# A change to a kernel

A Trainium2 kernel in raw Bass. Each change is traced through the code before it is run; then its result is given, and at the end why.

## The inputs

From the reference program:

~~~python
D_MODEL = 1024
BATCH = 1
SEQ = 512
DEPTH = 2
DEC_BATCH = 8
DEC_SEQ = 16
PAST_LEN = 256
CHUNK = 64
MIX_WIDTH = D_MODEL
RET_WIDTH = MIX_WIDTH // 2
CONV_WIDTH = MIX_WIDTH - RET_WIDTH
N_RET_HEADS = 4
RET_HEAD_DIM = RET_WIDTH // N_RET_HEADS
CONV_K = 3
D_FF = 4 * D_MODEL
ROPE_BASE = 10000.0
RMS_EPS = 1e-6
GN_EPS = 1e-5
IN_COLS = 4 * RET_WIDTH + 3 * CONV_WIDTH
SPLITS = [RET_WIDTH, 2 * RET_WIDTH, 3 * RET_WIDTH, 4 * RET_WIDTH,
          4 * RET_WIDTH + CONV_WIDTH, 4 * RET_WIDTH + 2 * CONV_WIDTH]
kernel_name = "hymba_retention_shortconv_stream_step"
_drawn_inputs = setup_inputs
def setup_inputs(seed: int = 0) -> dict:
    key = jax.random.key(seed)
    ks = jax.random.split(key, 13)
    f32 = jnp.float32
    nrm = jax.random.normal
    return {
        "x_prompt": nrm(ks[0], (BATCH, SEQ, D_MODEL), f32),
        "x_sample": nrm(ks[1], (DEC_BATCH, DEC_SEQ, D_MODEL), f32),
        "state_ret": 0.1 * nrm(ks[2], (DEPTH, DEC_BATCH, N_RET_HEADS, RET_HEAD_DIM, RET_HEAD_DIM), f32),
        "state_conv": nrm(ks[3], (DEPTH, DEC_BATCH, CONV_K - 1, CONV_WIDTH), f32),
        "ln1_w": 1.0 + 0.02 * nrm(ks[4], (DEPTH, D_MODEL), f32),
        "w_in": nrm(ks[5], (DEPTH, D_MODEL, IN_COLS), f32) * D_MODEL ** -0.5,
        "conv_w": nrm(ks[6], (DEPTH, CONV_WIDTH, CONV_K), f32) * CONV_K ** -0.5,
        "ret_norm_w": 1.0 + 0.02 * nrm(ks[7], (DEPTH, RET_WIDTH), f32),
        "w_out": nrm(ks[8], (DEPTH, MIX_WIDTH, D_MODEL), f32) * MIX_WIDTH ** -0.5,
        "ln2_w": 1.0 + 0.02 * nrm(ks[9], (DEPTH, D_MODEL), f32),
        "w_mlp_up": nrm(ks[10], (DEPTH, D_MODEL, D_FF), f32) * D_MODEL ** -0.5,
        "w_mlp_down": nrm(ks[11], (DEPTH, D_FF, D_MODEL), f32) * D_FF ** -0.5,
        "ln_f_w": 1.0 + 0.02 * nrm(ks[12], (D_MODEL,), f32),
    }
def setup_inputs(seed=0):
    import zlib
    import numpy as np
    out = dict(_drawn_inputs(seed))
    spreads = {}
    factors = {'ret_norm_w': 5.777, 'ln_f_w': 8.339, 'ln2_w': 3.457}
    for name, (base, spread) in spreads.items():
        noise = np.random.default_rng([zlib.crc32(name.encode()), seed]).standard_normal(out[name].shape)
        drawn = base * np.exp(spread * noise) if base else spread * noise
        out[name] = __import__('jax').numpy.asarray(drawn.astype(out[name].dtype))
    for name, factor in factors.items():
        out[name] = (out[name] * factor).astype(out[name].dtype)
    return out
~~~

## The kernel

This version passes the check below. Parts that the changes do not touch are left out, as marked.

~~~python
import math
import numpy as np
import concourse.bass as bass
from concourse import mybir
from contextlib import ExitStack
DEPTH, D, TOK, SEQ, NB, NS = 2, 1024, 640, 512, 8, 16
P = 128
NT = TOK // P
SAMPLE = NT - 1
KT = D // P
H, HD, RW, CW = 4, 128, 512, 512
FT = CW // P
HALF = TOK // 2
NBLK = 4 * D // 1024
# ... lines 15 to 18 left out
ORDER = [SAMPLE, 0, 1, 2, 3]
# ... lines 20 to 65 left out
B11, B21, SUM_1112, SUM_111222, SUM_1222, B22, SUM_ALL = range(PRODUCTS)
SAMPLE_PARTS = [1, 0, 2]
SAMPLE_PART = {B11: 0, B21: 1, SUM_1222: 0, B22: 2}
QUADS = 2 * NBLK + 2
# ... lines 70 to 85 left out
def mlp_steps():
    out = []
    for b in range(OUT, NBLK):
        for i in range(PRODUCTS):
            out += [("up", b, i, h) for h in range(2)]
        for i in range(PRODUCTS):
            if i in (SUM_1222, B22):
                out.append(("down sample", b, i))
            out += [("down", b, i, h, pair) for h in range(2) for pair in range(2)]
            if i in (B11, B21):
                out.append(("down sample", b, i))
# ... lines 97 to 99 left out
def half_used(item, h):
# ... lines 101 to 104 left out
    return STEP["down sample", b, i] if i in (B11, B21) else STEP["down", b, i, h, 1]
X_ADDS = ([(B11, p) for p in range(2)] + [(B21, "sample")]
          + [(i, p) for i in (B21, SUM_1112, SUM_111222, SUM_1222) for p in range(2)] + [(B22, "sample")]
          + [(i, p) for i in (B22, SUM_ALL) for p in range(2)])
def x_adds_to(b, i, which):
    return (b + 1) * len(X_ADDS) + X_ADDS.index((i, which)) + 1
# ... lines 111 to 121 left out
def program(nc, x_p, x_s, state_ret, state_conv, norm_rows, ln2_w, w_in, conv_w, ret_w, w_out, w_up, w_down,
# ... lines 123 to 127 left out
    with ctx:
        KB = 1024
        at = [(nc.sbuf_base + 31) // 32 * 32]
# ... lines 131 to 140 left out
        x_wide = place("x", [P, NT, D + 2], f32)
        x, x_eps = x_wide[:, :, 0:D], x_wide[:, :, 0:D + 1]
        def x_left(t):
            first = t * (D + 2)
            return x_wide[:].rearrange("p t c -> p (t c)")[:, first - 1:first + D // 2]
# ... lines 146 to 167 left out
        squares_out = place("squares_out", [P, 2, D + 2], f32, inner_at)
# ... lines 169 to 188 left out
        xn_wide = place("xn", [P, 2, D + 2], f32, temp_at)
        xn = xn_wide[:, :, 0:D]
# ... lines 191 to 205 left out
        squares_2 = place("squares_2", [P, 2, D + 2], f32, norm_at + 20 * KB)
# ... lines 207 to 225 left out
        norm_row = place("norm_row", [P, D], f32)
# ... lines 227 to 231 left out
        right_sums = place("right_sums", [P, 2], f32)
        y_right = place("y_right", [P, 2, D // 2], f32, norm_at)
# ... lines 234 to 238 left out
        minus_half, plus_half = halves_of[:, 0:H], halves_of[:, H:]
# ... lines 240 to 303 left out
            def at(self, layer, n):
                assert not isinstance(n, int) or n + self.start > 0
                return layer * self.per_layer + (n + self.start)
# ... lines 307 to 312 left out
        norm_row_in = Signal("norm_row_in", 32)
# ... lines 314 to 320 left out
        step_done = Signal("step_done", len(STEPS), start=1)
# ... lines 322 to 336 left out
        product_copied = Signal("product_copied", (NBLK + 1) * len(COPIES))
        hidden_summed = Signal("hidden_summed", (NBLK + 1) * len(C_SUMS))
        hidden_mixed = Signal("hidden_mixed", 2 * (NBLK + 1))
        last_relu = Signal("last_relu", 2 * NBLK)
        quarter_relu = Signal("quarter_relu", 3 * NBLK)
        hidden_ready = Signal("hidden_ready", 5 * NBLK)
        mid_hi = Signal("mid_hi", 3 * (NBLK + 1))
        mid_lo = Signal("mid_lo", 3 * (NBLK + 1))
        mid_diff = Signal("mid_diff", NBLK + 1)
        a_diff = Signal("a_diff", len(DIFFS) * (NBLK + 1))
        a_hi = Signal("a_hi", PRODUCTS * (NBLK + 1))
        a_lo = Signal("a_lo", PRODUCTS * (NBLK + 1))
        x_added = Signal("x_added", (NBLK + 1) * len(X_ADDS), start=1)
# ... lines 350 to 383 left out
        right_root = ctx.enter_context(nc.semaphore("right_root"))
        tile_weighted = ctx.enter_context(nc.semaphore("tile_weighted"))
        tile_scaled = ctx.enter_context(nc.semaphore("tile_scaled"))
        right_squares = ctx.enter_context(nc.semaphore("right_squares"))
        right_weighted = ctx.enter_context(nc.semaphore("right_weighted"))
# ... lines 389 to 403 left out
        def settle(eng):
            eng.sem_inc(waits_passed, 1)
        @block.sync
        def _(sp):
# ... lines 408 to 411 left out
            def refill(layer, quad, products):
                for i in products:
                    sp.wait_ge(half_lo.sem, half_lo.at(layer, 2 * ((quad - 1) * PRODUCTS + i) + 2))
                    settle(sp)
                    load_quarter(layer, quad, {B21: "11", SUM_1222: "12", B22: "21", SUM_ALL: "22"}[i])
            def load_unit(layer, chunk, half, src, index):
                if chunk is not None:
                    sp.wait_ge(w_lo_ready.sem, w_lo_ready.at(layer, made(chunk - 1, half)))
                    settle(sp)
# ... lines 421 to 423 left out
            def load_norm_row(table, index):
                sp.dma_start(norm_row[:], table[bass.ds(index, 1), :].to_broadcast([P, D])).then_inc(
                    norm_row_in.sem, 16)
# ... lines 427 to 435 left out
            sp.dma_start(norm_row[:], norm_rows[0:1, :].to_broadcast([P, D])).then_inc(norm_row_in.sem, 16)
# ... lines 437 to 445 left out
            for layer in range(DEPTH):
# ... lines 447 to 450 left out
                settle(sp)
# ... lines 452 to 467 left out
                settle(sp)
# ... lines 469 to 480 left out
                settle(sp)
# ... lines 482 to 484 left out
                settle(sp)
# ... lines 486 to 496 left out
                sp.wait_ge(step_done.sem, step_done.at(layer, STEP["up", NBLK - 1, SUM_ALL, 1] + 1))
                settle(sp)
                if layer < DEPTH - 1:
                    next_layer = nc.s_assert_within(
                        layer + 1, 0, DEPTH - 1,
                        skip_runtime_bounds_check_because="the branch is taken for layer < DEPTH - 1 only")
# ... lines 503 to 505 left out
                settle(sp)
                for i in range(2):
                    sp.wait_ge(state_out[i].sem, state_out[i].at(layer, 32))
                    settle(sp)
            for p in range(NT):
# ... lines 511 to 513 left out
                else:
                    sp.wait_ge(xn_ready.sem, xn_ready.at(DEPTH, p + (p < 2)))
# ... lines 516 to 518 left out
                else:
                    sp.dma_start(dst[:, 0:D // 2], x[:, t, 0:D // 2]).then_inc(y_out, 16)
                if p == 3:
                    sp.wait_ge(right_scaled, 1)
                    sp.dma_start(dst[:, D // 2:], y_right[:, 0]).then_inc(y_out, 16)
            sp.wait_ge(y_out, 16 * (NT + 2))
        @block.tensor
        def _(pe):
# ... lines 527 to 556 left out
            def turn(layer, what):
# ... lines 558 to 579 left out
                if kind == "past":
                    pe.wait_ge(past_in.sem, past_in.at(layer, 16))
                    settle(pe)
# ... lines 583 to 640 left out
            for layer in range(DEPTH):
# ... lines 642 to 712 left out
                def wait_banks(b, i, h):
# ... lines 714 to 722 left out
                    elif i == B11:
                        pe.wait_ge(x_added.sem, x_added.at(layer, x_adds_to(b - 1, B22, ("sample", 1)[h])))
                    elif i == B21:
                        pe.wait_ge(x_added.sem, x_added.at(layer, x_adds_to(b - 1, (SUM_ALL, B21)[h], 1)))
# ... lines 727 to 779 left out
                def down(b):
                    for i in range(PRODUCTS):
                        if i == SUM_1222:
                            pe.wait_ge(x_added.sem, x_added.at(layer, x_adds_to(b, B21, "sample")))
                        if i in (SUM_1222, B22):
                            down_sample(b, i)
                        for h in range(2):
                            for pair in range(2):
                                if h == 0:
# ... lines 789 to 803 left out
                                    else:
                                        read = {SUM_111222: B11, SUM_1222: SUM_111222, B22: SUM_1112,
                                                SUM_ALL: SUM_1222}[i]
                                        pe.wait_ge(x_added.sem, x_added.at(layer, x_adds_to(b, read, pair)))
# ... lines 808 to 810 left out
                                if b == NBLK - 1 and i == SUM_ALL and (h, pair) == (0, 0):
                                    pe.wait_ge(x_added.sem, x_added.at(layer, x_adds_to(b, B21, 1)))
                                    if layer < DEPTH - 1:
# ... lines 814 to 847 left out
                for b in range(NBLK):
# ... lines 849 to 851 left out
        def _(act):
# ... lines 853 to 864 left out
            def square(layer, base, p, tile):
# ... lines 866 to 869 left out
                nc.scalar.activation((squares_2 if base else xn_wide)[:, p % 2, 0:D + 1], x_eps[:, tile], ACT.Square,
                                     scale=MEAN, accum_out=sums[:, p:p + 1]).then_inc(squares.sem, 1)
# ... lines 872 to 912 left out
            def square1(layer, p):
                act.wait_ge(x_in[ORDER[p]], 16)
                act.wait_ge(x_added.sem, x_added.at(layer, 0))
# ... lines 916 to 936 left out
            for layer in range(DEPTH):
# ... lines 938 to 952 left out
                    act.wait_ge(small_done.sem, small_done.at(layer, SMALL["S", 0] + 1))
# ... lines 954 to 1081 left out
                def out_square(p):
                    done = [(B22, "sample"), (B22, 0), (B22, 1), (SUM_ALL, 0), (SUM_ALL, 1)][p]
                    act.wait_ge(x_added.sem, x_added.at(layer, x_adds_to(OUT, *done)))
                    square(layer, NT, p, ORDER[p])
                def square_hidden(b, hh, of, scale):
# ... lines 1087 to 1089 left out
                    nc.scalar.activation(hh, hh, ACT.Square).then_inc(hidden_ready.sem, 1)
                def last_half(b, h):
# ... lines 1092 to 1095 left out
                    nc.scalar.activation(hh, hh, ACT.Square).then_inc(hidden_ready.sem, 1)
                def mid_hi_of(b, n):
# ... lines 1098 to 1103 left out
                    if b != OUT:
                        product = {0: SUM_1222, 1: B21, 2: B22}[n]
                        act.wait_ge(step_done.sem, step_done.at(layer, STEP["down sample", b - 1, product] + 1))
# ... lines 1107 to 1166 left out
                        square_hidden(b, up11, B21, 1.0)
                        copy_product(b, SUM_111222, 1)
                        in_diff_hi_of(3)
                        weight_half(item + 5, 0)
                    else:
                        weight_half(item + 1, 1)
                        weight_half(item + 2, 0)
                        copy_product(b, B11, 0)
                        weight_half(item + 2, 1)
                        copy_product(b, B11, 1)
                        weight_half(item + 3, 0)
                        weight_half(item + 3, 1)
                        square_hidden(b, up11, B21, 1.0)
                        copy_product(b, SUM_1112, 0)
                        weight_half(item + 4, 0)
                        copy_product(b, SUM_1112, 1)
                        weight_half(item + 4, 1)
                        copy_product(b, SUM_111222, 0)
                        weight_half(item + 5, 0)
                        copy_product(b, SUM_111222, 1)
                    weight_half(item + 5, 1)
                    a_item_hi(b, B11)
                    weight_half(item + 6, 0)
                    weight_half(item + 6, 1)
                    weight_half(item + 7, 0)
                    square_hidden(b, up22, SUM_1222, -1.0)
                    weight_half(item + 7, 1)
                    square_hidden(b, up12, B22, -1.0)
                    last_half(b, 0)
                    a_item_hi(b, B21)
                    weight_half(item + 8, 0)
                def down(b):
                    item = down_item(b, 0)
                    if b != OUT:
                        last_half(b, 1)
                        mid_hi_of(b, 1)
                        mid_hi_of(b, 0)
                    weight_half(item + 1, 1)
                    a_item_hi(b, SUM_1112)
                    weight_half(item + 2, 0)
                    weight_half(item + 2, 1)
                    a_item_hi(b, SUM_111222)
                    mid_hi_of(b, 2)
                    weight_half(item + 3, 0)
                    weight_half(item + 3, 1)
                    weight_half(item + 4, 0)
                    weight_half(item + 4, 1)
                    a_item_hi(b, SUM_1222)
                    weight_half(item + 5, 0)
                    weight_half(item + 5, 1)
                    a_item_hi(b, B22)
                    weight_half(item + 6, 0)
                    weight_half(item + 6, 1)
                    a_item_hi(b, SUM_ALL)
                    if b == OUT:
                        out_square(0)
                        weight_half(item + 7, 0)
                        out_square(1)
                        out_square(2)
                        for p in range(3):
                            read_tile(p)
                        weight_half(item + 7, 1)
                    elif b < NBLK - 1:
                        weight_half(item + 7, 0)
                        weight_half(item + 7, 1)
                        weight_half(item + 8, 0)
                a_item_hi(OUT, B11)
                weight_half(PRODUCTS, 0)
                first_tap(2)
                weight_half(PRODUCTS, 1)
                first_tap(3)
                read_turn(layer, ("tail",))
                a_item_hi(OUT, B21)
                weight_half(PRODUCTS + 1, 0)
                mid_hi_of(OUT, 1)
                mid_hi_of(OUT, 0)
                down(OUT)
                for b in range(NBLK):
                    up(b)
                    down(b)
# ... lines 1247 to 1252 stand in the diff
                    for c in range(2):
                        read_turn(layer + 1, ("n1", 0, c))
                    act.wait_ge(x_added.sem, x_added.at(layer, x_adds_to(NBLK - 1, B22, 1)))
                    square(layer + 1, 0, 2, ORDER[2])
                    act.wait_ge(half_lo.sem, half_lo.at(layer, 2 * ITEMS))
                    split_first(layer + 1, 1)
                    for c in range(2):
                        read_turn(layer + 1, ("n1", 1, c))
            act.wait_ge(x_added.sem, x_added.at(DEPTH - 1, x_adds_to(NBLK - 1, B22, 1)))
# ... lines 1262 to 1271 stand in the diff
            xx = x[:, ORDER[2]]
            nc.scalar.activation(xx, xx, ACT.Copy, scale=rstd[:, 2:3]).then_inc(tile_scaled, 1)
            act.wait_ge(tile_scaled, 1)
            for p in (3, 4):
                act.wait_ge(x_added.sem, x_added.at(DEPTH - 1, x_adds_to(NBLK - 1, SUM_ALL, p - 3)))
                act.wait_ge(right_root, p - 2)
                nc.scalar.activation(squares_out[:, 0, 0:D // 2 + 1] if p == 3 else squares_out[:, 1, 0:D // 2 + 1], x_left(ORDER[p]),
                                     ACT.Square, scale=MEAN, accum_out=sums[:, p:p + 1]).then_inc(squares.sem, 1)
            for p in (3, 4):
                act.wait_ge(rstd_ready.sem, rstd_ready.at(DEPTH, p + 1))
                act.wait_ge(right_weighted, p - 2)
                nc.scalar.activation(y_right[:, p - 3], y_right[:, p - 3], ACT.Copy, scale=rstd[:, p:p + 1]
                                     ).then_inc(right_scaled, 1)
            t = ORDER[4]
            act.wait_ge(right_scaled, 2)
            act.dma_start(y_p[0, t * P:(t + 1) * P, D // 2:], y_right[:, 1]).then_inc(y_out, 16)
        @block.gpsimd
        def _(pool):
            nc.gpsimd.memset(minus_half, -0.5).then_inc(half_ready, 1)
            nc.gpsimd.memset(plus_half, 0.5).then_inc(half_ready, 1)
            nc.gpsimd.memset(x_wide[:, :, D:D + 1], math.sqrt(D * LN_EPS)).then_inc(half_ready, 1)
            pool.wait_ge(half_ready, 3)
            eps_n, turn_of = [0], [0]
            def rstd_of(out, tmp, src, scale, eps, done):
                settle(pool)
                nc.gpsimd.tensor_scalar(tmp, src, scale, eps, ALU.mult, ALU.add).then_inc(eps_step.sem, 1)
                eps_n[0] += 1
                pool.wait_ge(eps_step.sem, eps_step.at(turn_of[0], eps_n[0]))
                nc.gpsimd.tensor_tensor(out, tmp, minus_half[:, 0:tmp.shape[1]], ALU.pow).then_inc(done.sem, 1)
            def row_rstd(layer, base, p):
                pool.wait_ge(squares.sem, squares.at(layer, base + p + 1))
                settle(pool)
                nc.gpsimd.tensor_tensor(rstd[:, p:p + 1], sums[:, p:p + 1], minus_half[:, 0:1], ALU.pow
                                        ).then_inc(rstd_ready.sem, 1)
            def rotate(layer, stage, p, dst, done):
                pool.wait_ge(vector_read.sem, vector_read.at(layer, MIX_VECTOR.index(GROUP[stage, p]) + 1))
                a = dst.rearrange("p (h c f) -> p h c f", h=H, c=2)
                b = rope_tmp[:].rearrange("p (h c f) -> p h c f", h=H, c=2)
                nc.gpsimd.tensor_tensor(a[:, :, 0], a[:, :, 0], b[:, :, 1], ALU.subtract)
                nc.gpsimd.tensor_tensor(a[:, :, 1], a[:, :, 1], b[:, :, 0], ALU.add).then_inc(done.sem, 1)
            def decay_k(layer, p):
                if p == 0:
                    pool.wait_ge(consts_in, 16)
                pool.wait_ge(turned.sem, turned.at(layer, TURN["k", p] + 1))
                kk = k_rot[:, ORDER[p]].rearrange("p (h f) -> p h f", h=H)
                nc.gpsimd.tensor_tensor(kk, kk, k_decay[:, int(p == 0)].unsqueeze(2).to_broadcast([P, H, HD]),
                                        ALU.mult).then_inc(k_decayed.sem, 1)
            def spread_q(layer, h):
                pool.wait_ge(turn_read.sem, turn_read.at(layer, TURN["q", 0] + 1))
                if h == 0:
                    pool.wait_ge(spread_zero.sem, spread_zero.at(layer, 1))
                else:
                    pool.wait_ge(small_done.sem, small_done.at(layer, SMALL["so", h - 1] + 1))
                settle(pool)
                ins = nc.gpsimd.tensor_copy(diagonal_blocks(q_spread), sample_cols(qT_s[:, h]))
                ins.then_inc(q_spread_ready.sem, 1)
            def spread_v(layer, h):
                if h >= 1:
                    pool.wait_ge(small_done.sem, small_done.at(layer, SMALL["sb", h - 1] + 1))
                vv = v[:, SAMPLE, h * HD:(h + 1) * HD]
                nc.gpsimd.tensor_tensor(v_spread[:], vv.unsqueeze(1).to_broadcast([P, NB, HD]),
                                        stream_of.unsqueeze(2).to_broadcast([P, NB, HD]), ALU.mult
                                        ).then_inc(v_spread_ready.sem, 1)
            def diagonal_blocks(t):
                a = t[:].rearrange("p b t -> p (b t)")
                a = a[:, 0:NB * (P + NS)] if NB * (P + NS) <= NB * P else a
                return bass.AP(tensor=a.tensor, offset=a.offset, ap=[list(a.ap[0]), [P + NS, NB], [1, NS]])
            def finish_o(layer, p):
                pool.wait_ge(o_normed.sem, o_normed.at(layer, STAT[p] + 1))
                if STAT[p] == 0:
                    pool.wait_ge(layer_rows_in.sem, layer_rows_in.at(layer, 32))
                oo = o[:, ORDER[p]]
                nc.gpsimd.tensor_tensor(oo, oo, ret_row[:], ALU.mult).then_inc(o_scaled.sem, 1)
            def group_norm(layer, p):
                pool.wait_ge(group_stats.sem, group_stats.at(layer, STAT[p] + 1))
                rstd_of(group_rstd[:], group_var[:], group_mv[:, :, 1], 1.0, GN_EPS, group_rstd_ready)
# ... lines 1348 to 1353 stand in the diff
                eps_n[0], turn_of[0] = 0, layer
                pool.wait_ge(step_done.sem, step_done.at(layer, 0))
                settle(pool)
                nc.gpsimd.memset(q_spread[:], 0.0).then_inc(spread_zero.sem, 1)
                for p in range(NT):
                    if 2 < p + 2 < NT:
                        row_rstd(layer, 0, p + 2)
                    rotate(layer, "K", p, k_rot[:, ORDER[p]], k_rotated)
                for p in range(NT):
                    decay_k(layer, p)
                pool.wait_ge(scalar_read.sem, scalar_read.at(layer, 1))
                spread_v(layer, 0)
                for p in range(NT):
                    if p == 2:
                        spread_q(layer, 0)
                    if p == 4:
                        serve_streams(layer, 1)
                    rotate(layer, "Q", p, q_rot[:, p % 2], q_rotated)
                serve_streams(layer, 2)
                group_norm(layer, 1)
                finish_o(layer, 1)
                serve_streams(layer, 3)
                for p in (2, 3, 0, 4):
                    group_norm(layer, p)
                    finish_o(layer, p)
                def add_onto(quad, onto, name, done):
                    settle(pool)
                    pool.dma_start(raws[:, slot_of(quad, onto)], quad_weights(layer, quad, name),
                                   accum_op=ALU.add).then_inc(done.sem, 16)
                def add_half(h):
                    quad, i = BY_DMA
                    pool.wait_ge(half_lo.sem, half_lo.at(layer, 2 * (quad * PRODUCTS + B11) + h + 1))
                    settle(pool)
                    pool.dma_start(raw_half(quad, "11", h), quad_weights(layer, quad, "12")[:, :, h * 256:(h + 1) * 256],
                                   accum_op=ALU.add).then_inc(first_summed[h].sem, 16)
                for quad in range(QUADS):
                    if quad == BY_DMA[0]:
                        slot = slot_of(quad, "12")
                        pool.wait_ge(slot_in[slot].sem, slot_in[slot].at(layer, 16 * (quad + 1)))
                    else:
                        pool.wait_ge(weights_summed.sem, weights_summed.at(layer, sums_to(quad, SUM_1112, 1)))
                    add_onto(quad, "12", "22", onto_12)
                    pool.wait_ge(half_lo.sem, half_lo.at(layer, 2 * (quad * PRODUCTS + SUM_111222) + 2))
                    add_onto(quad, "11", "21", onto_11)
                    if quad == 1:
                        for t in range(3):
                            row_rstd(layer, NT, t)
                        add_half(0)
                        for t in range(3, NT):
                            row_rstd(layer, NT, t)
# ... lines 1404 to 1415 stand in the diff
        def _(dve):
            dve.sem_inc(vector_read.sem, 1)
            dve.sem_inc(x_added.sem, 1)
            f = lambda t: t.bitcast(f32)
            def split_unit(layer, chunk, half, part=None):
                ks = slice(0, 4) if part is None else slice(2 * part, 2 * part + 2)
                if part != 1:
                    dve.wait_ge(w_hi_ready.sem, w_hi_ready.at(layer, made(chunk, half)))
                ins = nc.vector.tensor_tensor(w_of(chunk, half, 1)[:, ks], w_raw[:, half, ks], f(w_of(chunk, half, 0)[:, ks]),
                                              ALU.subtract)
                if part != 0:
                    ins.then_inc(w_lo_ready.sem, 1)
            def split_first(layer, half, pieces=range(PIECES)):
                for k in pieces:
                    dve.wait_ge(w_hi_ready.sem, w_hi_ready.at(layer, made(0, half, k)))
                    nc.vector.tensor_tensor(w_of(0, half, 1)[:, k], w_raw[:, half, k], f(w_of(0, half, 0)[:, k]),
                                            ALU.subtract).then_inc(w_lo_ready.sem, 1)
            def split_chunk(layer, chunk):
                for half in range(2):
                    split_unit(layer, chunk, half)
            def normalise(layer, base, p, tile, row_count):
                dve.wait_ge(rstd_ready.sem, rstd_ready.at(layer, base + p + 1))
                dve.wait_ge(norm_row_in.sem, norm_row_in.at(layer, row_count))
                nc.vector.scalar_tensor_tensor(out=xn[:, p % 2], in0=x[:, tile], scalar=rstd[:, p:p + 1],
                                               in1=norm_row[:], op0=ALU.mult, op1=ALU.mult).then_inc(xn_ready.sem, 1)
            def normalise_last(p, width=D):
                dve.wait_ge(rstd_ready.sem, rstd_ready.at(DEPTH, p + 1))
                dve.wait_ge(norm_row_in.sem, norm_row_in.at(DEPTH, 16))
                xx = x[:, ORDER[p], 0:width]
                nc.vector.scalar_tensor_tensor(out=xx, in0=xx, scalar=rstd[:, p:p + 1], in1=norm_row[:, 0:width],
                                               op0=ALU.mult, op1=ALU.mult).then_inc(xn_ready.sem, 1)
            def weigh_tile():
                dve.wait_ge(norm_row_in.sem, norm_row_in.at(DEPTH, 16))
                dve.wait_ge(squares.sem, squares.at(DEPTH, 3))
                xx = x[:, ORDER[2]]
                nc.vector.tensor_tensor(xx, xx, norm_row[:], ALU.mult).then_inc(tile_weighted, 1)
            def weigh_right(p):
                nc.vector.tensor_tensor(y_right[:, p - 3], x[:, ORDER[p], D // 2:], norm_row[:, D // 2:], ALU.mult
                                        ).then_inc(right_weighted, 1)
            def read_n2_lo(tile, c, src):
                for half, cols, of in n2_parts(tile):
                    if half and c == 0:
                        continue
                    hi, lo = mlp_in[SUM_ALL if half else (B11, B21)[c]]
                    ins = nc.vector.tensor_tensor(lo[:, :, cols], src[:, :, of], f(hi[:, :, cols]), ALU.subtract)
                    if half:
                        ins = nc.vector.tensor_tensor(t_diff[:, :, cols], t21[:, :, cols], src[:, :, of], ALU.subtract)
                ins.then_inc(turn_lo.sem, 1)
            def read_turn_lo(layer, what):
                n = TURN[what]
                src = turned_in(what)[:].rearrange("p (k t) -> p k t", k=4)
                if what[0] == "n2":
                    dve.wait_ge(turn_read.sem, turn_read.at(layer, n + 1))
                    read_n2_lo(ORDER[what[1]], what[2], src)
                    return
                p, c = what[1:]
                ks, tile = slice(4 * c, 4 * c + 4), ORDER[p]
                hi, lo = norm_hi, norm_lo
                cols = norm_cols(tile)
                dve.wait_ge(turn_read.sem, turn_read.at(layer, n + 1))
                nc.vector.tensor_tensor(lo[:, ks, cols], src, f(hi[:, ks, cols]), ALU.subtract
                                        ).then_inc(turn_lo.sem, 1)
            def wait_group(layer, n):
                dve.wait_ge(group_done.sem, group_done.at(layer, n + 1))
            def rope(layer, stage, p, dst, done):
                n = GROUP[stage, p]
                src = mix_bank[n % 3][:].rearrange("p (h f) -> p h f", f=HD // 2)
                wait_group(layer, n)
                if (stage, p) == ("K", 0):
                    dve.wait_ge(consts_in, 16)
                if stage == "Q" and p >= 2:
                    dve.wait_ge(turned.sem, turned.at(layer, TURN["q", p - 2] + 1))
                tab = [cos_sin[:, ORDER[p], c].unsqueeze(1).to_broadcast([P, 2 * H, HD // 2]) for c in range(2)]
                nc.vector.tensor_tensor(dst.rearrange("p (h f) -> p h f", f=HD // 2), src, tab[0], ALU.mult)
                if (stage, p) != ("K", 0):
                    prev = done.at(layer, p) if p else k_rotated.at(layer, NT)
                    dve.wait_ge((done if p else k_rotated).sem, prev)
                nc.vector.tensor_tensor(rope_tmp[:].rearrange("p (h f) -> p h f", f=HD // 2), src, tab[1], ALU.mult
                                        ).then_inc(vector_read.sem, 1)
            def stats(layer, p):
# ... lines 1496 to 1504 left out
                settle(dve)
# ... lines 1506 to 1558 left out
            def add_to_x(layer, b, i, which):
                if which == "sample":
                    dve.wait_ge(step_done.sem, step_done.at(layer, STEP["down sample", b, i] + 1))
# ... lines 1562 to 1570 left out
                nc.vector.tensor_tensor(xx, xx, src[:], op).then_inc(x_added.sem, 1)
            normalise(0, 0, 0, ORDER[0], 16)
# ... lines 1573 to 1576 left out
            normalise(0, 0, 1, ORDER[1], 16)
# ... lines 1578 to 1580 left out
            normalise(0, 0, 2, ORDER[2], 16)
            for layer in range(DEPTH):
                for p in range(NT):
# ... lines 1584 to 1586 left out
                    if 2 < p + 2 < NT:
                        normalise(layer, 0, p + 2, ORDER[p + 2], 16)
# ... lines 1589 to 1824 left out
                def up(b):
# ... lines 1826 to 1828 left out
                    if b == 0:
                        weight_half(item, 1)
                        normalise(layer, NT, 3, ORDER[3], 32)
                        weight_half(item + 1, 0)
                        normalise(layer, NT, 4, ORDER[4], 32)
# ... lines 1834 to 1857 left out
                        weight_sum(q, SUM_111222, 1)
                        hidden_sum(b, B21, 0)
                        weight_half(item + 3, 0)
                        hidden_sum(b, B21, 1)
                        weight_half(item + 3, 1)
                        weight_half(item + 4, 0)
                        weight_half(item + 4, 1)
                    hidden_mix(b, 0)
                    if b == 0:
                        in_diff_lo_of(3)
                    weight_half(item + 5, 0)
                    hidden_mix(b, 1)
                    weight_half(item + 5, 1)
                    a_item_lo(b, B11)
                    hidden_sum(b, SUM_1222, 0)
                    weight_half(item + 6, 0)
                    hidden_sum(b, SUM_1222, 1)
                    weight_half(item + 6, 1)
                    hidden_sum(b, B22, 0)
                    hidden_sum(b, B22, 1)
                    weight_half(item + 7, 0)
                    weight_sum(q + 1, SUM_1112, 0)
                    weight_half(item + 7, 1)
                    weight_sum(q + 1, SUM_1112, 1)
                    a_item_lo(b, B21)
                    weight_half(item + 8, 0)
                def down(b):
                    q, item = 2 * b + 3, down_item(b, 0)
                    if b != OUT:
                        sample_lo(b, 1)
                        sample_lo(b, 0)
                    a_difference(b, SUM_1112)
                    weight_half(item + 1, 1)
                    sample_difference(b)
                    a_difference(b, SUM_1222)
                    for p in range(2):
                        add_to_x(layer, b, B11, p)
                    a_item_lo(b, SUM_1112)
                    a_difference(b, SUM_111222)
                    weight_half(item + 2, 0)
                    weight_half(item + 2, 1)
                    weight_sum(q, SUM_111222, 0)
                    weight_sum(q, SUM_111222, 1)
                    sample_lo(b, 2)
                    a_item_lo(b, SUM_111222)
                    a_difference(b, B22)
                    weight_half(item + 3, 0)
                    weight_half(item + 3, 1)
                    add_to_x(layer, b, B21, "sample")
                    weight_half(item + 4, 0)
                    for p in range(2):
                        add_to_x(layer, b, B21, p)
                    weight_half(item + 4, 1)
                    for p in range(2):
                        add_to_x(layer, b, SUM_1112, p)
                    a_item_lo(b, SUM_1222)
                    for p in range(2):
                        add_to_x(layer, b, SUM_111222, p)
                    weight_half(item + 5, 0)
                    weight_half(item + 5, 1)
                    a_item_lo(b, B22)
                    weight_half(item + 6, 0)
                    for p in range(2):
                        add_to_x(layer, b, SUM_1222, p)
                    weight_half(item + 6, 1)
                    a_item_lo(b, SUM_ALL)
                    add_to_x(layer, b, B22, "sample")
                    if b == OUT:
                        add_to_x(layer, b, B22, 0)
                        normalise(layer, NT, 0, ORDER[0], 32)
                        add_to_x(layer, b, B22, 1)
                        weight_half(item + 7, 0)
                        normalise(layer, NT, 1, ORDER[1], 32)
                        read_turn_lo(layer, ("n2", 0, 0))
                        dve.wait_ge(turned.sem, turned.at(layer, TURN["n2", 0, 1] + 1))
                        normalise(layer, NT, 2, ORDER[2], 32)
                        read_turn_lo(layer, ("n2", 0, 1))
                        read_tile_lo(1)
                        read_tile_lo(2)
                        return
# ... lines 1938 to 1945 stand in the diff
                        weight_half(item + 7, 1)
                        weight_sum(q + 1, SUM_1112, 1)
                        weight_half(item + 8, 0)
                for ft in range(FT):
                    dve.wait_ge(tap0_ready.sem, tap0_ready.at(layer, ft + 1))
                    zp, zs = z[:, ft % 2, 0:SEQ], sample_cols(z[:, ft % 2, SEQ:TOK])
                    for tap in (1, 2):
                        w = conv_taps[:, ft, tap:tap + 1]
                        nc.vector.scalar_tensor_tensor(out=zp, in0=u[:, ft, tap:tap + SEQ], scalar=w, in1=zp,
                                                       op0=ALU.mult, op1=ALU.add)
                        nc.vector.scalar_tensor_tensor(out=zs, in0=u_sample(ft, tap), scalar=w, in1=zs,
                                                       op0=ALU.mult, op1=ALU.add).then_inc(tap_step.sem, 1)
                        dve.wait_ge(tap_step.sem, tap_step.at(layer, 2 * ft + tap))
                    for half in range(2):
                        n = GROUP["B", ft, half]
                        wait_group(layer, n)
                        of = bank[B_BANKS[n - GROUP["B", 0, 0]]]
                        for to, first, width in ((SEQ + 64 * half, (256, 0)[half], 64), (256 * half, (0, 64)[half], 256)):
                            ins = nc.vector.tensor_tensor(hidden[:, 1, ft, to:to + width], z[:, ft % 2, to:to + width],
                                                          of[:, first:first + width], ALU.mult)
                        ins.then_inc(vector_read.sem, 1)
                        if (ft, half) == (FT - 1, 0):
                            a_item_lo(OUT, B21)
                    if ft == 0:
                        a_item_lo(OUT, B11)
                        weight_half(PRODUCTS, 0)
                    elif ft == 1:
                        weight_half(PRODUCTS, 1)
                        weight_sum(1, SUM_1112, 0)
                    elif ft == 2:
                        weight_sum(1, SUM_1112, 1)
                weight_half(PRODUCTS + 1, 0)
                sample_lo(OUT, 1)
                sample_lo(OUT, 0)
                down(OUT)
                for b in range(NBLK):
                    up(b)
                    down(b)
                if layer < DEPTH - 1:
                    split_first(layer + 1, 0)
                    normalise(layer + 1, 0, 1, ORDER[1], 16)
                    for c in range(2):
                        read_turn_lo(layer + 1, ("n1", 0, c))
                    for p in range(2):
                        add_to_x(layer, NBLK - 1, SUM_ALL, p)
                    split_first(layer + 1, 1)
                    normalise(layer + 1, 0, 2, ORDER[2], 16)
                    for c in range(2):
# ... lines 1994 to 2003 stand in the diff
    pos = np.concatenate([np.arange(SEQ), np.tile(256 + np.arange(NS), NB)]).astype(np.float32)
    half = HD // 2
    inv = (10000.0 ** (-np.arange(half, dtype=np.float64) / half)).astype(np.float32)
    ang = (pos[:, None] * inv[None, :]).astype(np.float64)
    cos_sin = np.stack([np.cos(ang), np.sin(ang)], 1).reshape(NT, P, HD).transpose(1, 0, 2)
    g = 1.0 - 2.0 ** (-5.0 - np.arange(H))
    m = np.arange(P)
    scale = HD ** -0.5
    masks, q_decay, k_decay = [], [], []
    for chunk in (P, NS):
        i = m % chunk
        same = (m[:, None] // chunk == m[None, :] // chunk) & (m[:, None] <= m[None, :])
        masks.append((scale * g[None, :, None] ** -(i[:, None, None] + 1.0) * same[:, None, :]).reshape(P, H * P))
        q_decay.append(g[None, :] ** (i[:, None] + 1.0))
        k_decay.append(scale * g[None, :] ** (chunk - 1.0 - i[:, None]))
    stream = (m[:, None] // NS == np.arange(NB)[None, :])
    return np.concatenate([np.eye(P), cos_sin.reshape(P, NT * HD), *masks, *q_decay, *k_decay, stream],
                          1).astype(np.float32)
def kernel(**inputs):
    import concourse.bacc as bacc
    from concourse.bass_utils import run_bass_kernel_spmd
    a = {k: np.ascontiguousarray(v) for k, v in inputs.items()}
    a["norm_rows"] = np.concatenate([a.pop("ln1_w"), a.pop("ln_f_w")[None, :]], 0)
    a["consts"] = shape_constants()
    nc = bacc.Bacc("TRN2", target_bir_lowering=False, num_devices=1, dynamic_dma_scratch_size=2048)
    names = ["x_prompt", "x_sample", "state_ret", "state_conv", "norm_rows", "ln2_w", "w_in", "conv_w",
             "ret_norm_w", "w_out", "w_mlp_up", "w_mlp_down", "consts"]
    args = [nc.dram_tensor("in_" + n, a[n].shape, mybir.dt.float32, kind="ExternalInput").ap() for n in names]
    outs = [("y_p", (1, SEQ, D)), ("y_s", (NB, NS, D)), ("ret_p", (DEPTH, 1, H, HD, HD)), ("conv_p", (DEPTH, 1, 2, CW)),
            ("ret_s", (DEPTH, NB, H, HD, HD)), ("conv_s", (DEPTH, NB, 2, CW))]
    args += [nc.dram_tensor("out_" + n, s, mybir.dt.float32, kind="ExternalOutput").ap() for n, s in outs]
    program(nc, *args)
    r = run_bass_kernel_spmd(nc, [{"in_" + n: a[n] for n in names}], core_ids=[0])
    return tuple(r.results[0]["out_" + n] for n, _ in outs)
~~~

## The check

Each version is built for the chip and then run in the instruction-level simulator with its race detector on. The run must end, and the outputs must be finite and agree with the reference within bounds. A version can fail by a data race, a semaphore race, a deadlock, NaN or inf, wrong values, a read of memory that it has not written, or a refusal by the build. The simulator fills memory that was never written with NaN and refuses most reads of bytes that still belong to an earlier tile. The race detector takes semaphore waits and drains, with what follows from them, as order. Queue order serves between TensorE's matmuls and transposes, except in the row-tile case below; on another engine it does not order a compute instruction's write after an earlier compute instruction's read, whatever the distance. It also counts as data races, when nothing orders them, two engines on one PSUM bank and 32-partition quadrant, reads included; two matmuls from different row tiles of one tiling mode into one bank and quadrant; and two Pool instructions in which different Q7 cores both read or both write the same 16 partitions, the cores being counted from each operand's start partition. A wait on an engine's compute instruction covers its earlier compute instructions. Most reads of SBUF or PSUM bytes last written under another tensor's name are refused, padding included.

## Change 1, to the kernel above

~~~diff
--- before.py
+++ after.py
@@ -1247,6 +1247,11 @@
                 for p in range(2):
                     act.wait_ge(x_added.sem, x_added.at(layer, x_adds_to(NBLK - 1, B22, ("sample", 0)[p])))
                     square(layer + 1, 0, p, ORDER[p])
+                    if p == 0 and layer == DEPTH - 1:
+                        for q in (3, 4):
+                            nc.scalar.activation(squares_out[:, 1, 0:D // 2 + 1], x_eps[:, ORDER[q], D // 2:], ACT.Square,
+                                                 accum_out=right_sums[:, q - 3:q - 2]).then_inc(right_squares, 1)
+                            act.wait_ge(right_squares, q - 2)
                 if layer < DEPTH - 1:
                     act.wait_ge(half_lo.sem, half_lo.at(layer, 2 * (ITEMS - 1)))
                     split_first(layer + 1, 0)
@@ -1262,10 +1267,6 @@
             nc.scalar.activation(squares_out[:, 0, 0:D + 1], x_eps[:, ORDER[2]], ACT.Square, scale=MEAN,
                                  accum_out=sums[:, 2:3]
                                  ).then_inc(squares.sem, 1)
-            for p in (3, 4):
-                nc.scalar.activation(squares_out[:, 1, 0:D // 2 + 1], x_eps[:, ORDER[p], D // 2:], ACT.Square,
-                                     accum_out=right_sums[:, p - 3:p - 2]).then_inc(right_squares, 1)
-                act.wait_ge(right_squares, p - 2)
             act.wait_ge(squares.sem, squares.at(DEPTH, 3))
             act.wait_ge(tile_weighted, 1)
             act.wait_ge(rstd_ready.sem, rstd_ready.at(DEPTH, 3))
@@ -1348,6 +1349,12 @@
             def serve_streams(layer, h):
                 spread_q(layer, h)
                 spread_v(layer, h)
+            def right_roots():
+                for p in (3, 4):
+                    pool.wait_ge(right_squares, p - 2)
+                    settle(pool)
+                    nc.gpsimd.tensor_tensor(x_left(ORDER[p])[:, 0:1], right_sums[:, p - 3:p - 2], plus_half[:, 0:1], ALU.pow
+                                            ).then_inc(right_root, 1)
             for p in range(3):
                 row_rstd(0, 0, p)
             for layer in range(DEPTH):
@@ -1404,12 +1411,9 @@
                         add_half(1)
                 for p in range(3):
                     row_rstd(layer + 1, 0, p)
+                    if p == 0 and layer == DEPTH - 1:
+                        right_roots()
                 assert eps_n[0] == eps_step.per_layer
-            for p in (3, 4):
-                pool.wait_ge(right_squares, p - 2)
-                settle(pool)
-                nc.gpsimd.tensor_tensor(x_left(ORDER[p])[:, 0:1], right_sums[:, p - 3:p - 2], plus_half[:, 0:1], ALU.pow
-                                        ).then_inc(right_root, 1)
             for p in (3, 4):
                 row_rstd(DEPTH, 0, p)
         @block.vector
@@ -1938,8 +1942,14 @@
                     if b < NBLK - 1:
                         weight_half(item + 7, 0)
                         weight_sum(q + 1, SUM_1112, 0)
+                    if b == NBLK - 1 and layer == DEPTH - 1:
+                        dve.wait_ge(x_added.sem, x_added.at(layer, x_adds_to(b, B22, "sample")))
+                        dve.wait_ge(norm_row_in.sem, norm_row_in.at(DEPTH, 16))
+                        weigh_right(3)
+                        weigh_right(4)
+                        normalise(layer + 1, 0, 0, ORDER[0], 16)
                     add_to_x(layer, b, B22, 0)
-                    if b == NBLK - 1:
+                    if b == NBLK - 1 and layer < DEPTH - 1:
                         normalise(layer + 1, 0, 0, ORDER[0], 16)
                     add_to_x(layer, b, B22, 1)
                     if b < NBLK - 1:
@@ -1994,10 +2004,8 @@
                         read_turn_lo(layer + 1, ("n1", 1, c))
             normalise(DEPTH, 0, 1, ORDER[1], 16)
             weigh_tile()
-            weigh_right(3)
             for p in range(2):
                 add_to_x(DEPTH - 1, NBLK - 1, SUM_ALL, p)
-            weigh_right(4)
             normalise_last(3, D // 2)
             normalise_last(4, D // 2)
 def shape_constants():
~~~

### Trace

1. Hunks in order.
 - ACT, layer tail: for `p == 0` in the last layer, two Square activations read `x_eps[:, ORDER[q], D // 2:]` (q = 3, 4), write `squares_out[:, 1, 0:513]` and `right_sums`, and increment and wait on `right_squares`.
 - ACT, final part: the same two activations are removed from after the tile `ORDER[2]` square.
 - Pool: new `right_roots()` with the old loop's body, writing `x_left(ORDER[p])[:, 0:1]` and incrementing `right_root`.
 - Pool: the call goes after `row_rstd(layer + 1, 0, 0)` in the last layer; the old loop after the layers goes.
 - DVE: in the last block of the last layer, waits on `x_added` and `norm_row_in`, then both `weigh_right` calls and `normalise(..., ORDER[0], 16)`, all before `add_to_x(layer, b, B22, 0)`. The old normalise is limited to earlier layers.
 - DVE tail: the two old `weigh_right` calls go.

2. Shapes of the moved squares. `x_eps` spans columns 0:1025, so `D // 2:` gives columns 512..1024, which is 513 elements, matching `0:D // 2 + 1`. Column 1024 holds the constant from the Pool memset of `D:D + 1`. `right_sums[:, 0:1]` and `[:, 1:2]` are one column each. ACT may read and write SBUF here, so the operands are legal.

3. Are the right halves of tiles `ORDER[3] = 2` and `ORDER[4] = 3` final by then? `out_square` gives the completing adds: `(B22, "sample")` for the sample tile, `(B22, 0)` and `(B22, 1)` for tiles 0 and 1, `(SUM_ALL, 0/1)` for tiles 2 and 3. Each add is one `tensor_tensor(xx, xx, src[:], op)`. The kernel takes `x_left` after `SUM_ALL`, but the right half before it, so `SUM_ALL` alters left columns only. Between the new place and the old lie only `(B22, 0)` and `(B22, 1)`, which complete tiles 0 and 1. In the seven-product scheme the B22 product enters one output block, the right columns of tiles 0 and 1. All `SUM_1222` adds precede `(B22, "sample")` in `X_ADDS` and on DVE. The exact `xx` is in lines left out, but the pairing fits that reading, so the values are final.

4. Order behind the new reads. ACT at `p == 0` has passed `x_adds_to(NBLK - 1, B22, "sample")`, whose last increment is DVE's sample add; earlier DVE adds are covered. DVE's own read-after-write in `weigh_right` is closed by the explicit `dve.wait_ge(x_added.sem, x_added.at(layer, x_adds_to(b, B22, "sample")))`. The Trainium skill's VectorE page says the drain does not make a same-engine dependent read safe, so this wait is what counts.

5. Reuse of `squares_out[:, 1]`. q = 3 writes, increments to 1, and ACT waits for 1; q = 4 writes, increments to 2, and ACT waits for 2. Later `p == 4` writes the same slot in the left square, after those waits. Slot 0 is used by tile `ORDER[2]` and then p = 3, with `squares` waited at 3 in between. No write meets another unordered.

6. Pool roots. `row_rstd(DEPTH, 0, 0)` waits `squares` at one; then `right_roots` waits `right_squares` 1 and 2, and ACT issues both before square p = 1. Then `row_rstd` p = 1 and 2 follow. `right_root` reaches 2, and ACT's left squares wait `right_root` at p - 2 = 1 and 2. ACT's p = 1 square never waits on Pool's root. `eps_n` is untouched, so the assert holds.

7. Does the earlier root write strike any x column in use? `x_left(t)[:, 0:1]` is flat element t·1026 - 1: for t = 2 column 1025 of tile 1, for t = 3 column 1025 of tile 2. Squares read to column 1024, tile adds and DMAs stay in 0..1023. The pending `(B22, 1)` add ends at column 1023 of tile 1. The accesses are disjoint; only the later left squares read those columns, behind `right_root`.

8. Could DVE's stall before `(B22, 0)` close a cycle? `normalise(DEPTH, 0, 0)` needs `rstd_ready` one, from Pool, from ACT's square 0, from the sample add already issued by DVE. Pool's preceding quad loop and ACT's weight work depend on DVE instructions issued earlier in that `down`. PE's SUM_ALL steps wait for `SUM_1222` adds, also earlier. : The norm row comes from SP, ahead of its wait on `step_done` of the last `up`. The chain runs one way.

9. `xn[:, 0]`: ACT's square 0 used this slot as scratch at the same point before the change. DVE's write follows through `rstd_ready`. Is `xn_ready` still counted rightly? Normalise 0, 1, then `normalise_last` 3, 4 give 1, 2, 3, 4, and SP waits p + (p < 2) = 1, 2, 3, 4. The counts agree.

10. `y_right` consumers: ACT waits `right_weighted` p - 2 and `rstd_ready`; both weighs are issued in order 3, 4, so count 1 means slot 0 and count 2 slot 1. `weigh_right` has no norm-row wait of its own, and the change puts `norm_row_in.at(DEPTH, 16)` in front. In the tail, `normalise_last` still has its waits on `rstd_ready` and the row.

11. Aliased bytes. `y_right` (4096 B) starts at `norm_at`, and `squares_out` at `inner_at`. They are now written while PE may still run B22's ordinary steps and SUM_ALL. Would an operand of those steps lie there? `squares_2` at `norm_at + 20 * KB` and `norm_hi` sized 8·640·4 = 20 KiB suggest that the norm region holds the mixing input; in layer 0 the next layer's `norm_hi` is refilled around SUM_ALL. That refill follows B22's matmuls, so it does not settle B22's own operands. The placements of `mlp_in`, the hidden buffers and the a-items are in left-out lines; the printed lines show no conflict and no proof against one.

12. Weighing. Counts, shapes, dependency chains and x columns all close. The riskiest accesses are the early writes to `y_right` and `squares_out`, whose older occupants are unseen; a conflict there would be a data race. The riskiest printed access, the early read of right halves, is closed by the `(B22, "sample")` wait on both engines. The forecast is that it passes, with an alias race as the alternative.

Verdict before the run: it passes the check (chance of passing: 73 in 100).

### Result

The version passed the check.

## Why change 1 passed

A near version failed with a data race:

~~~text
RaceCondition: Single-core race (core 0)
READ(x_49) without proper synchronization with prior op WRITE(x_49) which is DVE instruction #1212, but this READ is only synchronized with DVE instructions through #1209.
Prior Instruction I-14119 : DVE TensorTensor wait:S[step_done]>=451 out=[dt.float32@x_49_set+2564:[[5130, 128], [1, 512]]] in=[dt.float32@x_49_set+2564:[[5130, 128], [1, 512]], dt.float32@pair2_set:[[1024, 128], [1, 512]]] op=AluOpType.subtract  update:S[x_added]++1
[cut]
~~~

From that version to this one:

~~~diff
--- before.py
+++ after.py
@@ -1944,4 +1944,5 @@
                         weight_sum(q + 1, SUM_1112, 0)
                     if b == NBLK - 1 and layer == DEPTH - 1:
+                        dve.wait_ge(x_added.sem, x_added.at(layer, x_adds_to(b, B22, "sample")))
                         dve.wait_ge(norm_row_in.sem, norm_row_in.at(DEPTH, 16))
                         weigh_right(3)
~~~

The riskiest spot is the early `weigh_right(3)` and `weigh_right(4)` on DVE. They read `x[:, ORDER[p], D // 2:]` of tiles 2 and 3, which DVE's own block adds finished writing only a few instructions earlier.

The line that keeps this right is `dve.wait_ge(x_added.sem, x_added.at(layer, x_adds_to(b, B22, "sample")))`. The sample add is the newest DVE `x_added` increment before it, so the wait covers every earlier add.

The near version lacks only that line. Its message names the prior write as DVE #1212, a subtract at `x_49_set+2564` of 512 elements. With 1026 elements per tile, 2·1026 + 512 = 2564: tile 2, columns 512 to 1023. The read, likely `weigh_right(3)`, was synchronised only through #1209. The norm-row wait orders DVE after SP's DMA, not after its own add.

The rule comes from the message and the Trainium skill's VectorE page: DVE queue order and its drain do not make a same-engine read-after-write safe. The race detector takes semaphore waits and drains, with what follows from them, as order, and the near version had neither here. ACT's early squares had their own wait on the same sample add.

On a chip. No chip run of this version is shown, and a pass in the simulator leaves that open.

The trace in hindsight. Step 4 decided it: it named the added wait as the order between DVE's adds and `weigh_right`, which the near run confirms. Step 3 has one false count: "Between the new place and the old lie only `(B22, 0)` and `(B22, 1)`". For `weigh_right(4)` the old place also followed both `SUM_ALL` adds of tiles 2 and 3; its clause "but the right half before it" fails for the same call. ACT's two old right-half squares had waited only for `(B22, 1)`, which fits step 3's remark that `SUM_ALL` alters left columns only, so its end stands. No other step's numbers are false. Step 3 inferred which columns each add changes, and step 11 the occupants of `norm_at` and `inner_at`, without the left-out lines that define them; the pass shows only that neither led to a fault under this checker.

To carry over. When a DVE read is moved up close behind DVE's own writes of the same bytes, look for a semaphore wait or a drain that covers the last of those writes; a wait on another input whose producer had not waited for them, here the norm row, does not order them.
